# A change to a kernel

A Trainium2 kernel in raw Bass. Each change is traced through the code before it is run; then its result is given, and at the end why.

## The inputs

From the reference program:

~~~python
D_MODEL = 1024
BATCH = 1
SEQ = 256
DEPTH = 2
EPS = 1e-6
D_FF = 2816
CONV_WIDTH = 4
D_RG = D_MODEL // 2
RG_BLOCKS = 8
RG_C = 8.0
ML_HEADS = 4
D_ML = D_MODEL // 2
ML_HEAD_DIM = D_ML // ML_HEADS
ML_CHUNK = 128
D_AB_IN = 2 * D_RG + 4 * D_ML + 2 * ML_HEADS
NSA_HEADS = 16
NSA_GROUPS = 4
NSA_HEAD_DIM = 64
NSA_KV = NSA_GROUPS * NSA_HEAD_DIM
NSA_WIDTH = NSA_HEADS * NSA_HEAD_DIM
CMP_BLOCK = 32
CMP_STRIDE = 16
CMP_HIDDEN = 256
SEL_BLOCK = 64
SEL_TOPN = 8
WINDOW = 256
NSA_QBLOCK = 64
NSA_BRANCHES = 3
D_NSA_IN = NSA_WIDTH + 6 * NSA_KV + NSA_BRANCHES * NSA_HEADS
FORCED_SCORE = 1e6
N_EVEN = (DEPTH + 1) // 2
N_ODD = DEPTH // 2
DEPTH_2 = 1
CTX_LEN = 256
GRID_W = 64
POOL_WINDOWS = (2, 4, 8, 16)
POOL_WIDTH = D_MODEL // 2
POOL_GROUP = POOL_WIDTH // len(POOL_WINDOWS)
RET_HEADS = 4
RET_DK = 128
RET_DV = 256
RET_CHUNK = 128
ROPE_BASE = 10000.0
QK_WIDTH = RET_HEADS * RET_DK
V_WIDTH = RET_HEADS * RET_DV
OFF_POOL = 0
OFF_Q = OFF_POOL + POOL_WIDTH
def setup_inputs(seed=0):
    out = dict(first_inputs(seed))
    for name, value in second_inputs(seed + 1).items():
        if name != "x":
            out[name + "_2"] = value
    return out
def setup_inputs(seed=0):
    import zlib
    import numpy as np
    out = dict(_drawn_inputs(seed))
    spreads = {}
    factors = {'rg_b_r': 27.541,
     'rg_b_i': 8.0,
     'ml_conv_b': 5.144,
     'ml_b_i': 64.0,
     'nsa_pe_k': 8.0,
     'nsa_k_b1': 39.263,
     'nsa_v_b1': 7.943,
     'nsa_b_gate': 4.309,
     'norm_mix_g_2': 7.103,
     'norm_ffn_g_2': 36.376,
     'pool_scale_2': 3.134,
     'ret_norm_g_2': 24.036,
     'final_g_2': 7.757}
    for name, (base, spread) in spreads.items():
        noise = np.random.default_rng([zlib.crc32(name.encode()), seed]).standard_normal(out[name].shape)
        drawn = base * np.exp(spread * noise) if base else spread * noise
        out[name] = __import__('jax').numpy.asarray(drawn.astype(out[name].dtype))
    for name, factor in factors.items():
        out[name] = (out[name] * factor).astype(out[name].dtype)
    return out
~~~

## The kernel

This version passes the check below. Parts that the changes do not touch are left out, as marked.

~~~python
import concourse.bass as bass
from concourse import mybir
import numpy as np
from contextlib import ExitStack
F32 = mybir.dt.float32
F32R = mybir.dt.float32r
U32 = mybir.dt.uint32
ALU = mybir.AluOpType
ACT = mybir.ActivationFunctionType
AX = mybir.AxisListType
P = 128
T = 256
TT = T // P
D = 1024
KD = D // P
# ... lines 16 to 20 left out
RAW, SPLIT = 6, 3
# ... lines 22 to 39 left out
WHOLE = {G_AB + 12, *range(G_NSA + 12, G_NSA + 16), *range(G_SECOND, G_SECOND + 24),
# ... lines 41 to 43 left out
        self.sem, self.base = sem, 0
    def at(self, n):
        return self.sem, n + self.base
# ... lines 47 to 53 left out
class Arena:
    def __init__(self, nc, tag, start, end):
        self.nc, self.tag, self.at, self.end = nc, tag, start, end
    def __call__(self, name, cols, parts=P, dt=F32):
# ... lines 58 to 60 left out
        assert self.at <= self.end, (self.tag, name, self.at, self.end)
        return t[:, :]
def sbuf_plan(nc):
    base = (nc.sbuf_base + 31) // 32 * 32
    end = nc.sbuf_usable_end // 32 * 32
    ring_end = base + (RAW + 2 * SPLIT) * TILE * 4
    keep = end - (3 * 8192 + 3200)
    return base, ring_end, keep, end
class Kernel:
    def __init__(self, nc, dram, out, stages):
        self.nc, self.dram, self.out, self.stages = nc, dram, out, stages
        self.ctx = ExitStack()
        self.base, self.ring_end, self.keep, self.end = sbuf_plan(nc)
# ... lines 74 to 77 left out
        keep = Arena(nc, "keep", self.keep, self.end)
        self.x = keep("x", TT * D).rearrange("p (t d) -> p t d", t=TT)
        self.xw = Arena(nc, "alias", keep.at, keep.at + 8192)("xT", KD * T).rearrange("p (k t) -> p k t", k=KD)
        self.spare_at = keep.at + 8192
        self.xT = tuple(keep(f"xT{n}", KD * T, dt=F32R).rearrange("p (k t) -> p k t", k=KD) for n in ("high", "low"))
        self.ident = keep("ident", P)
        self.gains = keep("gains", 8 * KD).rearrange("p (n k) -> p n k", n=8)
        self.stat = keep("stat", 64)
        self.modT = keep("modT", 48 * 2).rearrange("p (c s) -> p c s", s=2)
        self.gA = keep("gA", 4 * KD).rearrange("p (n k) -> p n k", n=4)
        self.psum = [self.ctx.enter_context(nc.psum_tensor(f"bank{i}", [P, 512], F32)) for i in range(8)]
        self.sems, self.own, self.keeping = {}, [], True
        self.next_load = self.next_high = self.next_low = 0
        self.first, self.tiles = 0, 0
        self.loaded = [self.counter(f"raw_loaded{s}") for s in range(RAW)]
        self.high_done, self.low_done, self.released = self.counters("high_made", "low_made", "tile_released")
# ... lines 94 to 96 left out
    def counter(self, name):
        if name not in self.sems:
            if self.keeping or name.startswith(("nrm_", "ffn_", "add_", "fn_")):
                sem = self.ctx.enter_context(self.nc.semaphore(name))
# ... lines 101 to 111 left out
    def counters(self, *names):
        return [self.counter(n) for n in names]
# ... lines 114 to 116 left out
        at = (n - self.first) % RAW * TILE
        return self.raw[:, at:at + TILE]
    def parts(self, n):
        at = (n - self.first) % SPLIT * TILE
# ... lines 121 to 131 left out
    def make_high(self, act, n, loop=0):
# ... lines 133 to 138 left out
        self.nc.scalar.activation(self.parts(n)[0], self.raw_slot(n), ACT.Copy).then_inc(self.high_done.sem, 1)
    def make_lows(self, pool, used_end):
        end = min(used_end + SPLIT, self.first + self.tiles)
        def low(n, loop=0):
            high, low_ = self.parts(n)
            if n in WHOLE:
                if n > self.first and n - 1 not in WHOLE:
                    pool.wait_ge(self.low_done.sem, n - self.first)
                pool.sem_inc(self.low_done.sem, 1)
                return
            pool.wait_ge(self.high_done.sem, loop + self.highs(n))
            self.nc.gpsimd.tensor_tensor(low_, self.raw_slot(n), high.bitcast(F32), ALU.subtract
                                         ).then_inc(self.low_done.sem, 1)
        n = self.next_low
        while n < end:
            turns = (end - n) // RAW
            if turns >= 2 and not any(n <= i < n + turns * RAW for i in WHOLE):
                with pool.Fori(0, turns) as turn:
                    for s in range(RAW):
                        low(n + s, turn * RAW)
                n += turns * RAW
            else:
                low(n)
                n += 1
        self.next_low = end
    def loads(self, sp, used_end, end=None):
        end = end or min([used_end + SPLIT + RAW, self.first + self.tiles] + [w + RAW for w in WHOLE if w >= used_end])
# ... lines 166 to 175 left out
        while n < end:
            turns = (end - n) // RAW
# ... lines 178 to 185 left out
        self.next_load = max(end, self.next_load)
# ... lines 187 to 192 left out
    def highs_from_psum(self, act, b0, out, filled, made, scale=None, bias=None):
        s_ = self.nc.scalar
        for b in range(KD // 2):
            act.wait_ge(*filled.at(b + 1))
            for k in (2 * b, 2 * b + 1):
                v = self.psum[b0 + b][:, (k % 2) * T:(k % 2 + 1) * T]
                if bias is not None:
                    s_.activation(v, v, ACT.Identity, scale=scale[:, k:k + 1], bias=bias[:, k:k + 1]).then_inc(made.sem, 1)
            if bias is not None:
                act.wait_ge(*made.at(4 * b + 2))
            for k in (2 * b, 2 * b + 1):
                v = self.psum[b0 + b][:, (k % 2) * T:(k % 2 + 1) * T]
                if bias is None and scale is not None:
                    ins = s_.activation(out[0][:, k, :], v, ACT.Copy, scale=scale[:, k:k + 1])
                else:
                    ins = s_.activation(out[0][:, k, :], v, ACT.Copy)
                ins.then_inc(made.sem, 1)
    def lows_from_psum(self, dve, b0, out, made, low, scale=None, bias=None):
        v_ = self.nc.vector
        step = 2 if bias is None else 4
        for b in range(KD // 2):
            dve.wait_ge(*made.at(step * (b + 1)))
            for k in (2 * b, 2 * b + 1):
                v = self.psum[b0 + b][:, (k % 2) * T:(k % 2 + 1) * T]
                h = out[0][:, k, :].bitcast(F32)
                if bias is None and scale is not None:
                    ins = v_.scalar_tensor_tensor(out[1][:, k, :], v, scale[:, k:k + 1], h, ALU.mult, ALU.subtract)
# ... lines 220 to 222 left out
    def norm_parts(self, src, outT, scale, bias, tag, work):
        nc, stat, ps = self.nc, self.stat, self.psum
        ss, rstd = stat[:, 0:TT], stat[:, TT:2 * TT]
        xs, split = work, isinstance(outT, tuple)
        squared, mean, root, scaled, turned, high, evac = self.counters(
            "nrm_squared", "nrm_mean", "nrm_root", "nrm_scaled", "nrm_turned", "nrm_high", "nrm_low")
        def on_act(act):
# ... lines 230 to 237 stand in the diff
            for k in (2, 3, 6, 7):
                act.wait_ge(*turned.at(k // 2 + 1))
                nc.scalar.activation(outT[:, k, :], ps[k // 2][:, (k % 2) * T:(k % 2 + 1) * T], ACT.Identity,
                                     scale=scale[:, k:k + 1],
                                     bias=bias[:, k:k + 1] if bias is not None else 0.0).then_inc(evac.sem, 1)
        def on_dve(dve):
            link = Chain(dve, self.dve_chain)
# ... lines 245 to 254 stand in the diff
            for k in (0, 1, 4, 5):
                dve.wait_ge(*turned.at(k // 2 + 1))
                if bias is not None:
                    nc.vector.tensor_scalar(outT[:, k, :], ps[k // 2][:, (k % 2) * T:(k % 2 + 1) * T], scale[:, k:k + 1],
                                            bias[:, k:k + 1], ALU.mult, ALU.add).then_inc(evac.sem, 1)
# ... lines 260 to 265 stand in the diff
                for k in (2 * b, 2 * b + 1):
                    for t in range(TT):
                        last = nc.tensor.transpose(ps[b][:, (k % 2) * T + t * P:(k % 2) * T + (t + 1) * P],
                                                   xs[:, t, k * P:(k + 1) * P], self.ident)
                last.then_inc(turned.sem, 1)
            pe.wait_ge(*evac.at(KD))
        def end():
            squared.base += TT
            mean.base += 1
            root.base += 1
            scaled.base += TT
            turned.base += KD // 2
# ... lines 278 to 284 stand in the diff
        with nc.Block() as block:
            @block.sync
            def _(sp):
                sp.dma_start(self.x, self.dram["x"].rearrange("(t p) d -> p t d", p=P)).then_inc(here.sem, 16)
                sp.dma_start(self.ident, self.dram["ident"]).then_inc(here.sem, 16)
                sp.dma_start(self.gains, self.dram["gains"].rearrange("p (n k) -> p n k", k=KD)).then_inc(here.sem, 16)
                self.loads(sp, self.first)
                sp.wait_ge(*here.at(48))
            @block.scalar
            def _(act):
                for n in range(SPLIT):
                    self.make_high(act, self.first + n)
            @block.gpsimd
            def _(pool):
                self.make_lows(pool, self.first)
        here.base += 48
    def ffn(self, g0, gain):
        nc, ps = self.nc, self.psum
        work = self.arena(f"ffn{g0}")
        xs = work("xs", TT * D).rearrange("p (t d) -> p t d", t=TT)
# ... lines 305 to 311 stand in the diff
        turned = self.counters("ffn_turned0", "ffn_turned1")
        hready = self.counters("ffn_hT0", "ffn_hT1")
        hhigh, acc = self.counters("ffn_hThigh", "ffn_acc")
        N = FFN_GROUPS
# ... lines 316 to 319 left out
        bank = lambda i, t: ps[2 * (i % 2) + t]
        with nc.Block() as block:
            @block.sync
            def _(sp):
# ... lines 324 to 329 stand in the diff
                norm_pe(pe)
                def gate_up(i, second, loop):
                    n = tile_b(i) if second else tile_a(i)
                    self.need(pe, n, 3 * loop)
                    high, low = self.parts(n)
                    for k in range(4):
                        cut = slice(k * 512, (k + 1) * 512)
                        for t in range(TT):
                            kk = k + 4 * second
                            last = self.product(bank(i, t)[:, :], [x[:, kk, t * P:(t + 1) * P] for x in self.xT],
# ... lines 340 to 379 left out
            def _(act):
                norm_act(act)
# ... lines 382 to 402 left out
            def _(dve):
                norm_dve(dve)
# ... lines 405 to 434 left out
        norm_end()
# ... lines 436 to 439 left out
    def store(self, src):
        nc = self.nc
        (stored,) = self.counters("stored")
        with nc.Block() as block:
            @block.sync
            def _(sp):
                sp.dma_start(self.out[0].rearrange("(t p) d -> p t d", p=P), src).then_inc(stored.sem, 16)
# ... lines 447 to 500 left out
    def ab(self):
        nc, ps, G = self.nc, self.psum, G_AB
# ... lines 503 to 511 left out
        xs = work("xs", TT * D).rearrange("p (t d) -> p t d", t=TT)
# ... lines 513 to 526 left out
        tiny = work("tiny", 96)
        Hn = work("Hn", TT * 4 * 129).rearrange("p (t h d) -> p t h d", t=TT, h=4)
        yT = self.xT
        wif_parts = tuple(work(f"wif{n}", 64, dt=F32R).rearrange("p (k f) -> p k f", f=8) for n in ("high", "low"))
# ... lines 531 to 537 stand in the diff
            def _(sp):
                for dst, name in ((taps.rearrange("p m k -> p (m k)"), "ab_taps"), (cols.rearrange("p n c -> p (n c)"), "ab_cols"),
                                  (wif.rearrange("p k f -> p (k f)"), "ab_if"), (bif, "ab_b"),
                                  (mask, "ab_mask"), (sel, "ab_sel")):
                    sp.dma_start(dst, self.dram[name]).then_inc(small.sem, 16)
                self.loads(sp, G + 12)
            @block.gpsimd
            def _(pool):
                nc.gpsimd.memset(xa[:, :, 0:3], 0.0).then_inc(z.sem, 1)
# ... lines 547 to 552 stand in the diff
                norm_pe(pe)
                for n in range(16):
                    if n >= 4:
                        pe.wait_ge(*freed.at(n - 3))
                    w = self.ring_tile(pe, G, n // 2)
                    self.stationary_cols(ps[n % 4][:, 0:T], w, n % 2, self.xT).then_inc(done.sem, 1)
                    if n % 2:
                        self.give_back(n // 2)
                for n in (16, 18):
                    pe.wait_ge(*freed.at(n - 2))
                    self.moving_cols(pe, [ps[(n + t) % 4][:, :] for t in range(TT)], G, 8 + (n - 16), self.xT, done)
                pe.wait_ge(*freed.at(18))
                pe.wait_ge(*wsplit.at(2))
                for t in range(TT):
                    for k in range(KD):
                        last = self.mm(ps[0][:, 8 * t:8 * t + 8], self.cut(self.xT, slice(None), k, slice(t * P, (t + 1) * P)),
# ... lines 569 to 578 left out
            def _(act):
                norm_act(act)
                act.wait_ge(*small.at(96))
                s_.activation(wif_parts[0], wif, ACT.Copy).then_inc(wsplit.sem, 1)
                for n in range(20):
# ... lines 584 to 586 left out
                    src = ps[n % 4]
                    if n < 4:
                        ins = s_.activation(xa[:, n, 3:], src[:, 0:T], ACT.Copy)
                    elif n < 8:
                        ins = s_.activation(ga[:, n - 4, :], src[:, 0:T], ACT.Gelu_apprx_tanh)
                    elif n < 16:
                        ins = s_.activation(qk[:, n - 8, 3:], src[:, 0:T], ACT.Copy)
                    elif n < 18:
                        ins = s_.activation(v1[:, n - 16, :, 0:128], src[:, :].rearrange("p (h d) -> p h d", h=4), ACT.Copy)
                    else:
                        ins = s_.activation(so[:, n - 18, :], src[:, :], ACT.Sigmoid)
# ... lines 598 to 604 left out
                s_.activation(ifn, ps[0][:, 0:16], ACT.Copy).then_inc(ifs.sem, 1)
# ... lines 606 to 609 left out
            def _(dve):
                norm_dve(dve)
# ... lines 612 to 616 left out
                for m in range(12):
                    src, dst = (xa[:, m, :], xc[:, m, :]) if m < 4 else (qk[:, m - 4, :], qc[:, m - 4, :])
                    dve.wait_ge(*freed.at(m + 1 if m < 4 else m + 5))
                    link(v_.tensor_scalar(dst, src[:, 0:T], taps[:, m, 0:1], taps[:, m, 4:5], ALU.mult, ALU.add))
                    for j in range(1, CONV):
                        ins = v_.scalar_tensor_tensor(dst, src[:, j:j + T], taps[:, m, j:j + 1], dst, ALU.mult, ALU.add)
# ... lines 623 to 625 left out
        norm_end()
# ... lines 627 to 637 left out
        dn, rc, ss, rt = (tiny[:, 48 + 8 * i:56 + 8 * i] for i in range(4))
        gates, sig, lamy, lamc, decays, u2, root, hs, ydone = self.counters(
            "ab_gates", "ab_sig", "ab_lamy", "ab_lamc", "ab_decays", "ab_u2", "ab_root", "ab_hs", "ab_y")
        r1, r3, r4, turned, colsr, mrow, sdone, e1, e2, pready, pv, hn, n1, n2, n3, turn2, yb = self.counters(
# ... lines 642 to 644 left out
        with nc.Block() as block:
# ... lines 646 to 649 left out
            def _(pool):
                self.make_lows(pool, G + 13)
# ... lines 652 to 697 left out
            def _(act):
# ... lines 699 to 712 left out
                for c in range(4):
                    s_.activation(a[:, c, :], r[:, c, :], ACT.Exp, scale=negc[:, c:c + 1])
                    s_.activation(u[:, c, :], r[:, c, :], ACT.Tanh, scale=posc[:, c:c + 1]).then_inc(decays.sem, 1)
                act.wait_ge(*turned.at(1))
                link(s_.activation(aCol, ps[3][:, 0:8], ACT.Copy))
                s_.activation(em, ps[3][:, 8:16], ACT.Exp, scale=-1.0).then_inc(colsr.sem, 1)
# ... lines 719 to 723 left out
                s_.activation(u.rearrange("p c t -> p (c t)"), u.rearrange("p c t -> p (c t)"), ACT.Sqrt
                              ).then_inc(root.sem, 1)
                for h in range(4):
                    act.wait_ge(*pv.at(h + 1))
                    s_.activation(Hn[:, :, h, :], ps[h % 2][:, :].rearrange("p (t n) -> p t n", t=2)[:, :, 0:129],
                                  ACT.Copy).then_inc(hn.sem, 1)
# ... lines 730 to 732 left out
                s_.activation(yT[0][:, 0:4, :], r, ACT.Copy).then_inc(ydone.sem, 1)
                act.wait_ge(*n1.at(1))
                s_.activation(rt, ss, ACT.Sqrt).then_inc(n2.sem, 1)
                act.wait_ge(*turn2.at(1))
                for c in range(4):
                    s_.activation(yT[0][:, 4 + c, :], ps[4 + c // 2][:, (c % 2) * T:(c % 2 + 1) * T], ACT.Copy,
                                  scale=cols[:, 3, c:c + 1]).then_inc(yb.sem, 1)
            @block.vector
            def _(dve):
# ... lines 742 to 785 left out
                dve.wait_ge(*root.at(1))
# ... lines 787 to 802 left out
                v_.tensor_scalar(ss, ss, 1.0 / ML_DH, EPS, ALU.mult, ALU.add).then_inc(n1.sem, 1)
# ... lines 804 to 827 left out
    def add_rows_product(self, g0, tile, actT, kn, end, scale=None):
        nc, ps = self.nc, self.psum
        done, added = self.counters("add_done", "add_added")
        with nc.Block() as block:
            @block.sync
            def _(sp):
                self.loads(sp, end)
# ... lines 835 to 839 left out
            def _(act):
                for n in range(g0 + tile + SPLIT, end + SPLIT):
                    self.make_high(act, n)
            @block.gpsimd
            def _(pool):
                self.make_lows(pool, end)
            @block.vector
            def _(dve):
                dve.wait_ge(*done.at(1))
                for t in range(TT):
                    for half in range(2):
                        xv = self.x[:, t, half * 512:(half + 1) * 512]
                        if scale is None:
# ... lines 853 to 856 left out
    def final_norm(self, name):
# ... lines 858 to 861 left out
        ss = self.stat[:, 0:2]
        here, a_, b_, c_, d_ = self.counters("fn_here", "fn_sq", "fn_mean", "fn_root", "fn_x")
        with nc.Block() as block:
            @block.sync
            def _(sp):
                sp.dma_start(gain, self.dram[name].partition_broadcast(P).rearrange("p a d -> p (a d)")).then_inc(here.sem, 16)
            @block.scalar
            def _(act):
                for t in range(TT):
                    nc.scalar.activation(sq[:, t, :], self.x[:, t, :], ACT.Square, accum_out=ss[:, t:t + 1]).then_inc(a_.sem, 1)
                act.wait_ge(*b_.at(1))
                nc.scalar.activation(ss, ss, ACT.Sqrt).then_inc(c_.sem, 1)
            @block.vector
            def _(dve):
                link = Chain(dve, self.dve_chain)
                dve.wait_ge(*a_.at(2))
                nc.vector.tensor_scalar(ss, ss, 1.0 / D, EPS, ALU.mult, ALU.add).then_inc(b_.sem, 1)
                dve.wait_ge(*c_.at(1))
                link(nc.vector.reciprocal(ss, ss))
                dve.wait_ge(*here.at(16))
                for t in range(TT):
                    nc.vector.scalar_tensor_tensor(self.x[:, t, :], self.x[:, t, :], ss[:, t:t + 1], gain,
                                                   ALU.mult, ALU.mult).then_inc(d_.sem, 1)
                dve.wait_ge(*d_.at(2))
        here.base += 16
# ... lines 887 to 890 left out
    def nsa(self):
        nc, ps, G = self.nc, self.psum, G_NSA
# ... lines 893 to 905 left out
        xs = work("xs", TT * D).rearrange("p (t d) -> p t d", t=TT)
# ... lines 907 to 924 left out
        sums = [work(f"sums{i}", 2) for i in range(4)]
        coef = [work(f"coef{i}", 2) for i in range(4)]
        gw_parts = tuple(work(f"gw{n}", 384, dt=F32R).rearrange("p (k n) -> p k n", k=KD) for n in ("high", "low"))
# ... lines 928 to 934 stand in the diff
            @block.sync
            def _(sp):
                for dst, name in ((w2.rearrange("p k n -> p (k n)"), "nsa_w2"), (pe_, "nsa_pe"), (b1, "nsa_b1"),
# ... lines 938 to 944 left out
            def _(pool):
                g_ = nc.gpsimd
                g_.memset(causal[:, P:T], 0.0).then_inc(z.sem, 1)
                for i in range(2):
# ... lines 949 to 954 stand in the diff
                norm_pe(pe)
                for n in range(20):
                    if n >= 4:
                        pe.wait_ge(*(fd if n % 2 else fa).at((n - 4) // 2 + 1))
                    w = self.ring_tile(pe, G, n // 2)
                    self.stationary_cols(ps[n % 4][:, 0:T], w, n % 2, self.xT).then_inc(done.sem, 1)
# ... lines 961 to 964 left out
                self.moving_cols(pe, [ps[t][:, :] for t in range(TT)], G, 10, self.xT, done)
                pe.wait_ge(*fa.at(10))
                pe.wait_ge(*gsplit.at(2))
                for t in range(TT):
                    for k in range(KD):
                        last = self.mm(ps[2][:, t * 48:(t + 1) * 48], self.cut(self.xT, slice(None), k, slice(t * P, (t + 1) * P)),
# ... lines 971 to 985 left out
            def _(act):
                norm_act(act)
                act.wait_ge(*small.at(16 * 9))
                s_.activation(gw_parts[0], gw, ACT.Copy).then_inc(gsplit.sem, 1)
                for n in range(0, 22, 2):
# ... lines 991 to 993 left out
                    unit(n, lambda o, i: s_.activation(o, i, ACT.Copy))[-1].then_inc(fa.sem, 1)
# ... lines 995 to 998 left out
            def _(dve):
                norm_dve(dve)
# ... lines 1001 to 1015 left out
        norm_end()
# ... lines 1017 to 1023 left out
        (hdone, hb, hready, c2, kready, repl, c4, rready, vbd, cscore, cexp, cpt, cpte, cdone, mxs, csum) = self.counters(
            "cm_hidden", "cm_bias", "cm_gelu", "cm_k2", "cm_kT", "cm_repl", "cm_R", "cm_Rs", "cm_vbd",
            "cm_scores", "cm_exp", "cm_turned", "cm_PT", "cm_out", "cm_max", "cm_scaled")
        with nc.Block() as block:
# ... lines 1028 to 1031 left out
            def _(pool):
                self.make_lows(pool, G + 13)
# ... lines 1034 to 1083 left out
            def _(act):
# ... lines 1085 to 1092 left out
                s_.activation(kcT, ps[6][:, 0:64], ACT.Copy).then_inc(kready.sem, 1)
                act.wait_ge(*c4.at(1))
                s_.activation(R.rearrange("p a d -> p (a d)"), ps[7][:, 0:128], ACT.Copy).then_inc(rready.sem, 1)
                act.wait_ge(*mxs.at(1))
                s2 = Sc.rearrange("p t h n -> p (t h n)")
                s_.activation(s2, s2, ACT.Exp, scale=SC).then_inc(cexp.sem, 1)
                act.wait_ge(*cpt.at(1))
                s_.activation(cPT, ps[6][:, :], ACT.Copy).then_inc(cpte.sem, 1)
# ... lines 1101 to 1155 left out
        with nc.Block() as block:
# ... lines 1157 to 1205 left out
            def _(act):
                def pt(n):
# ... lines 1208 to 1210 left out
                    s_.activation(PT[n % 4], ps[6 + units[n][2]][:, 0:384], ACT.Copy).then_inc(spt.sem, 1)
# ... lines 1212 to 1226 left out
            def _(dve):
# ... lines 1228 to 1249 left out
                for t in range(TT):
                    for a in range(2):
                        v_.tensor_copy(xs[:, t, a * 512:(a + 1) * 512], ps[2 * t + a][:, :]).then_inc(ofin.sem, 1)
# ... lines 1253 to 1284 left out
    def second(self):
        nc, ps, G = self.nc, self.psum, G_SECOND
# ... lines 1287 to 1290 left out
        hcT = tuple(work(f"hcT{n}", 2048, dt=F32R).rearrange("p (k t) -> p k t", k=KD) for n in ("high", "low"))
# ... lines 1292 to 1295 left out
        ctx_in, xs = (early(n, TT * D).rearrange("p (t d) -> p t d", t=TT) for n in ("ctx", "xs"))
# ... lines 1297 to 1312 left out
        rowed, turned = self.counters("s2_rowed", "s2_turned")
        wfb = work("wfb", 16).rearrange("p (s h t) -> p s h t", s=2, h=4)
        small, silu, ada, mods, sfirst, slast = self.counters("s2_small", "s2_silu", "s2_ada", "s2_mods", "s2_lgy", "s2_lg")
        with nc.Block() as block:
            @block.sync
            def _(sp):
# ... lines 1319 to 1323 left out
                sp.dma_start(ctx_in, self.dram["ctx"].rearrange("(t p) d -> p t d", p=P)).then_inc(small.sem, 16)
                self.loads(sp, G + 24, end=G + 30)
            @block.gpsimd
            def _(pool):
                self.make_lows(pool, G + 22)
            @block.scalar
            def _(act):
# ... lines 1331 to 1335 left out
                for j in range(12):
# ... lines 1337 to 1339 left out
                    s_.activation(adarow[j % 2], ps[j % 2][0:2, :], ACT.Copy).then_inc(rowed.sem, 1)
# ... lines 1341 to 1368 left out
            def _(dve):
# ... lines 1370 to 1379 left out
                link(v_.tensor_tensor(self.modT, ps[4][:, 0:96].rearrange("p (c s) -> p c s", s=2),
                                      adab.unsqueeze(2).to_broadcast([P, 48, 2]), ALU.add))
                for n, (part, s, g) in enumerate(((1, 0, 6), (1, 1, 6), (4, 0, 7))):
                    v_.scalar_tensor_tensor(self.gA[:, n, :], self.modT[:, 8 * part:8 * part + 8, s], 1.0,
# ... lines 1384 to 1398 stand in the diff
        with nc.Block() as block:
            @block.sync
            def _(sp):
# ... lines 1402 to 1407 stand in the diff
                npe(pe)
                pairs = units[::2]
                for n, (b, c, _) in enumerate(pairs):
                    if n >= 2:
                        pe.wait_ge(*freed.at(2 * n - 2))
                    self.moving_cols(pe, [ps[(2 * n + t) % 4][:, :] for t in range(TT)], G, 24 + 2 * b, hcT if c else self.xT,
# ... lines 1414 to 1416 left out
            def _(act):
                nact(act)
                for n, (b, c, t) in enumerate(units):
# ... lines 1420 to 1425 left out
                    src, half = ps[n % 4][:, :], slice(((b + 1) % 2) * 512, ((b + 1) % 2) * 512 + 512)
                    if b == 0:
                        ins = s_.activation(pn[:, t, :], src, ACT.Copy)
                    elif b == 1:
                        ins = s_.activation(qkn[:, t, 0:512], src, ACT.Copy)
                    elif b == 2:
                        ins = s_.activation(kc[:, t, :] if c else qkn[:, t, 512:], src, ACT.Copy, scale=KS)
                    elif b < 5:
                        ins = s_.activation((vc if c else vn)[:, t, half], src, ACT.Copy)
                    elif b < 7:
                        ins = s_.activation(gn[:, t, half], src, ACT.Silu)
                    elif b < 9:
                        ins = s_.activation(gp[:, t, half], src, ACT.Sigmoid)
                    else:
                        ins = s_.activation(gr[:, t, half], src, ACT.Sigmoid)
                    ins.then_inc(freed.sem, 1)
            @block.vector
            def _(dve):
                ndve(dve)
        nend()
# ... lines 1446 to 1449 left out
        here, p1, p2, p3, p4, p5 = self.counters("pl_here", "pl_d", "pl_ds", "pl_m", "pl_ms", "pl_out")
# ... lines 1451 to 1455 left out
        with nc.Block() as block:
            @block.sync
            def _(sp):
                sp.dma_start(R0, self.dram["band"]).then_inc(here.sem, 16)
                self.loads(sp, G + 49)
            @block.gpsimd
            def _(pool):
                self.make_lows(pool, G + 49)
            @block.tensor
            def _(pe):
                pe.wait_ge(*here.at(16))
# ... lines 1467 to 1481 left out
            def _(act):
                act.wait_ge(*p1.at(1))
                for b in range(2):
                    ins = s_.activation(dT[:, 2 * b:2 * b + 2, :], ps[b][:, :].rearrange("p (g t) -> p g t", g=2), ACT.Copy)
                ins.then_inc(p2.sem, 1)
                act.wait_ge(*p3.at(1))
                for g in range(4):
                    s_.activation(mT[:, g, :], ps[2 + g // 2][:, (g % 2) * T:(g % 2 + 1) * T], ACT.Copy,
                                  scale=pscale[:, g:g + 1]).then_inc(p4.sem, 1)
# ... lines 1491 to 1507 left out
        for s, n in ((here, 16), (p1, 1), (p2, 1), (p3, 1), (p4, 4), (p5, 1)):
# ... lines 1509 to 1514 left out
        with nc.Block() as block:
# ... lines 1516 to 1518 left out
            def _(act):
# ... lines 1520 to 1523 left out
                for n in range(2):
                    act.wait_ge(*c5_.at(n + 1))
                    for b in range(2):
                        s_.activation(qkT[:, 4 * n + 2 * b:4 * n + 2 * b + 2, :],
                                      ps[4 + 2 * n + b][:, :].rearrange("p (h t) -> p h t", h=2), ACT.Copy).then_inc(c6_.sem, 1)
                act.wait_ge(*c3_.at(1))
                for b in range(4):
                    s_.activation(S[:, b // 2, 2 * (b % 2):2 * (b % 2) + 2, :], ps[b][:, :].rearrange("p (h e) -> p h e", h=2),
                                  ACT.Copy).then_inc(c4_.sem, 1)
# ... lines 1533 to 1568 left out
        with nc.Block() as block:
# ... lines 1570 to 1578 left out
            def _(act):
                act.wait_ge(*here2.at(32))
                for s in range(2):
                    for h in range(4):
                        s_.activation(qd[:, s, h, :], rows_[:, s, :], ACT.Exp, scale=lg[:, 4 * s + h:4 * s + h + 1]).then_inc(d3.sem, 1)
# ... lines 1584 to 1587 left out
                for h in range(4):
                    act.wait_ge(*y_.at(h + 1))
                    s_.activation(yv[:, :, h, :], ps[2 + h % 2][:, :].rearrange("p (t e) -> p t e", t=TT), ACT.Copy).then_inc(ye.sem, 1)
                act.wait_ge(*v1_.at(1))
                s_.activation(mv[:, :, 1], mv[:, :, 1], ACT.Sqrt).then_inc(v2_.sem, 1)
                for k in (2, 3, 6, 7):
                    act.wait_ge(*tn.at(k // 2 + 1))
                    s_.activation(rT[:, k, :], ps[4 + k // 2][:, (k % 2) * T:(k % 2 + 1) * T], ACT.Copy,
                                  scale=rnorm[:, k:k + 1]).then_inc(te.sem, 1)
# ... lines 1597 to 1667 left out
        o1, o2, o3, o4, o5, o6, o7 = self.counters("mo_ret", "mo_merged", "mo_turned", "mo_mT", "mo_g1", "mo_g1s", "mo_out")
        g1 = R0[:, 0:1024]
        mgT = Rh.rearrange("p (k t) -> p k t", k=KD)
        with nc.Block() as block:
            block.sync(lambda sp: self.loads(sp, G + 57))
            block.gpsimd(lambda pool: self.make_lows(pool, G + 57))
# ... lines 1674 to 1689 left out
            def _(act):
                act.wait_ge(*o5.at(1))
                for b in range(2):
                    s_.activation(g1[:, b * 512:(b + 1) * 512], ps[4 + b][:, :], ACT.Copy).then_inc(o6.sem, 1)
                for k in (2, 3, 6, 7):
                    act.wait_ge(*o3.at(k // 2 + 1))
                    s_.activation(mgT[:, k, :], ps[4 + k // 2][:, (k % 2) * T:(k % 2 + 1) * T], ACT.Copy).then_inc(o4.sem, 1)
# ... lines 1697 to 1716 left out
    def peer(self):
        nc, ps, G = self.nc, self.psum, G_SECOND
# ... lines 1719 to 1741 left out
        xs = tmp("xs", TT * D).rearrange("p (t d) -> p t d", t=TT)
        xw = tmp("xw", KD * T).rearrange("p (k t) -> p k t", k=KD)
# ... lines 1744 to 1758 left out
        experts = self.dram["experts"]
        done, freed, here, sdone, sfree, xhigh, xlow = self.counters("pr_done", "pr_freed", "pr_here", "pr_scores", "pr_sfreed",
                                                                    "pr_xhigh", "pr_xlow")
# ... lines 1762 to 1768 stand in the diff
                sp.dma_start(iota, self.dram["iota"]).then_inc(here.sem, 16)
                sp.dma_start(keys, self.dram["stream"][N_TILES]).then_inc(here.sem, 16)
                self.loads(sp, N_TILES)
                sp.wait_ge(*self.released_at(N_TILES - 1))
                for s in range(2):
                    sp.dma_start(xraw[:, s, 0, :], experts[s, :, 0:D]).then_inc(uloaded[s].sem, 16)
# ... lines 1775 to 1780 stand in the diff
                def scores(b):
                    pe.wait_ge(*freed.at(4 * b + 4))
                    if b >= 2:
# ... lines 1784 to 1790 left out
                npe(pe)
                pe.wait_ge(*here.at(32))
                for n in range(16):
                    if n >= 4:
                        pe.wait_ge(*freed.at(n - 3))
                    self.stationary_cols(ps[n % 4][:, 0:T], self.ring_tile(pe, G, 57 + n // 2), n % 2, xw
# ... lines 1797 to 1804 left out
                for t in range(TT):
                    for b, src in enumerate((weight, i1, i2)):
                        rows = src.rearrange("p (t r) k -> p t (r k)", t=TT)[:, t]
# ... lines 1808 to 1810 left out
            def _(act):
                def scores_out(b):
                    for t in range(TT):
                        act.wait_ge(*sdone.at(2 * b + t + 1))
                        s_.activation(sc[:, 8 * b + 4 * t:8 * b + 4 * t + 4, :],
                                      ps[4 + 2 * (b % 2) + t][:, :].rearrange("p (r n) -> p r n", r=4),
                                      ACT.Copy).then_inc(sfree.sem, 1)
                nact(act)
                act.wait_ge(self.counters("nrm_low")[0].sem, self.counters("nrm_low")[0].base + KD)
                s_.activation(self.xT[0], xw, ACT.Copy).then_inc(xhigh.sem, 1)
                for n in range(16):
                    act.wait_ge(*done.at(n + 1))
                    s_.activation(qT[:, n, :], ps[n % 4][:, 0:T], ACT.Copy).then_inc(freed.sem, 1)
# ... lines 1824 to 1829 left out
            def _(dve):
                link = Chain(dve, self.dve_chain)
                def top16(rows, src, spare, values, index):
                    n0 = rows[0]
                    for r in rows:
                        last = v_.max(values[:, r, 0:8], src[:, r - n0, :])
                    link(last)
                    for r in rows:
                        last = v_.max_index(index[:, r, 0:8], values[:, r, 0:8], src[:, r - n0, :])
                    for r in rows:
                        last = v_.match_replace(spare[:, r - n0, :], values[:, r, 0:8], src[:, r - n0, :], -3.0e38)
# ... lines 1841 to 1847 left out
                ndve(dve)
                dve.wait_ge(*xhigh.at(1))
                v_.tensor_tensor(self.xT[1], xw, self.xT[0].bitcast(F32), ALU.subtract).then_inc(xlow.sem, 1)
                dve.wait_ge(*here.at(32))
# ... lines 1852 to 1880 left out
                link(v_.reciprocal(sm, sm))
# ... lines 1882 to 1893 left out
        with nc.Block() as block:
# ... lines 1895 to 1939 left out
            def _(act):
                with act.Fori(0, QUADS // 4) as turn:
                    for b in range(4):
                        act.wait_ge(*wmm.at(turn * 4 + (b + 1)))
                        s_.activation(Wt[:, bass.ds((turn * 4 + b) * 4, 4), :], ps[b][:, :].rearrange("p (t i) -> p t i", t=4),
                                      ACT.Copy).then_inc(wev.sem, 1)
# ... lines 1946 to 1951 left out
        with nc.Block() as block:
# ... lines 1953 to 1989 left out
            def _(act):
                def u_high(n, b, turn):
                    act.wait_ge(*uloaded[b].at(turn * 16 + 16))
                    s_.activation(U[0][:, b, :], xraw[:, b, 0, :], ACT.Copy).then_inc(uh.sem, 1)
                def v_high(n, b, turn):
                    act.wait_ge(*vloaded[b].at(turn * 16 + 16))
                    s_.activation(V[0][:, b, :], xraw[:, b, 1, :], ACT.Copy).then_inc(vh.sem, 1)
# ... lines 1997 to 2019 left out
                for b in range(2):
                    s_.activation(g2[:, b * 512:(b + 1) * 512], ps[b][:, :], ACT.Copy).then_inc(gc.sem, 1)
# ... lines 2022 to 2234 left out
~~~

## The check

Each version is built for the chip and then run in the instruction-level simulator with its race detector on. The run must end, and the outputs must be finite and agree with the reference within bounds. A version can fail by a data race, a semaphore race, a deadlock, NaN or inf, wrong values, a read of memory that it has not written, or a refusal by the build. The simulator fills memory that was never written with NaN and refuses most reads of bytes that still belong to an earlier tile.

## Change 1, to the kernel above

~~~diff
--- before.py
+++ after.py
@@ -230,8 +230,8 @@
             for t in range(TT):
                 nc.scalar.activation(xs[:, t, :], src[:, t, :], ACT.Square,
                                      accum_out=ss[:, t:t + 1]).then_inc(squared.sem, 1)
-            act.wait_ge(*mean.at(1))
-            nc.scalar.activation(rstd, ss, ACT.Sqrt).then_inc(root.sem, 1)
+            act.wait_ge(*root.at(1))
+            nc.scalar.activation(xs[:, 1, :], src[:, 1, :], ACT.Copy, scale=rstd[:, 1:2]).then_inc(scaled.sem, 1)
             if split:
                 self.highs_from_psum(act, 0, outT, turned, high, scale, bias)
                 return
@@ -245,10 +245,7 @@
             dve.wait_ge(*squared.at(TT))
             nc.vector.tensor_scalar(ss, ss, 1.0 / D, EPS, ALU.mult, ALU.add).then_inc(mean.sem, 1)
             dve.wait_ge(*root.at(1))
-            link(nc.vector.reciprocal(rstd, rstd))
-            for t in range(TT):
-                nc.vector.tensor_scalar(xs[:, t, :], src[:, t, :], rstd[:, t:t + 1], None,
-                                        ALU.mult).then_inc(scaled.sem, 1)
+            nc.vector.tensor_scalar(xs[:, 0, :], src[:, 0, :], rstd[:, 0:1], None, ALU.mult).then_inc(scaled.sem, 1)
             if split:
                 self.lows_from_psum(dve, 0, outT, high, evac, scale, bias)
                 return
@@ -260,6 +257,9 @@
                 else:
                     nc.vector.tensor_scalar(outT[:, k, :], ps[k // 2][:, (k % 2) * T:(k % 2 + 1) * T], scale[:, k:k + 1],
                                             None, ALU.mult).then_inc(evac.sem, 1)
+        def on_pool(pool):
+            pool.wait_ge(*mean.at(1))
+            nc.gpsimd.tensor_scalar(rstd, ss, -0.5, None, ALU.pow).then_inc(root.sem, 1)
         def on_pe(pe):
             pe.wait_ge(*scaled.at(TT))
             for b in range(KD // 2):
@@ -278,7 +278,7 @@
             evac.base += KD
             if split:
                 high.base += KD if bias is None else 2 * KD
-        return on_act, on_dve, on_pe, end
+        return on_act, on_dve, on_pool, on_pe, end
     def start(self):
         nc = self.nc
         (here,) = self.counters("start_loaded")
@@ -305,7 +305,7 @@
         sg = [work(f"silu{t}", 256) for t in range(TT)]
         h = [work(f"h{t}", 256) for t in range(TT)]
         hT = [[work(f"hT{t}{n}", 256, dt=F32R) for n in range(2)] for t in range(TT)]
-        norm_act, norm_dve, norm_pe, norm_end = self.norm_parts(
+        norm_act, norm_dve, norm_pool, norm_pe, norm_end = self.norm_parts(
             self.x, self.xT, self.gains[:, gain, :], None, f"ffn{g0}", xs)
         silu = self.counters("ffn_silu0", "ffn_silu1")
         made = self.counters("ffn_h0", "ffn_h1")
@@ -324,6 +324,7 @@
                 self.loads(sp, g0 + FFN_TILES)
             @block.gpsimd
             def _(pool):
+                norm_pool(pool)
                 self.make_lows(pool, g0 + FFN_TILES)
             @block.tensor
             def _(pe):
@@ -531,7 +532,7 @@
         ifn = work("ifn", 16)
         wsplit, ifs, silus = self.counters("ab_wif", "ab_if", "ab_silu")
         small, done, freed, conv, z = self.counters("ab_small", "ab_done", "ab_freed", "ab_conv", "ab_padded")
-        norm_act, norm_dve, norm_pe, norm_end = self.norm_parts(
+        norm_act, norm_dve, norm_pool, norm_pe, norm_end = self.norm_parts(
             self.x, self.xT, self.gains[:, 1, :], None, "ab", xs)
         with nc.Block() as block:
             @block.sync
@@ -547,6 +548,7 @@
                 nc.gpsimd.memset(qk[:, :, 0:3], 0.0).then_inc(z.sem, 1)
                 nc.gpsimd.memset(v1[:, :, :, 128:129], 1.0).then_inc(z.sem, 1)
                 nc.gpsimd.memset(ones, 1.0).then_inc(z.sem, 1)
+                norm_pool(pool)
                 self.make_lows(pool, G + 10)
             @block.tensor
             def _(pe):
@@ -928,7 +930,7 @@
         (gsplit,) = self.counters("nsa_gw")
         small, done, fa, fd, z, gsum = self.counters("nsa_small", "nsa_done", "nsa_freed_act", "nsa_freed_dve",
                                                     "nsa_zero", "nsa_gates")
-        norm_act, norm_dve, norm_pe, norm_end = self.norm_parts(
+        norm_act, norm_dve, norm_pool, norm_pe, norm_end = self.norm_parts(
             self.x, self.xT, self.gains[:, 4, :], None, "nsa", xs)
         UNITS = 23
         with nc.Block() as block:
@@ -949,6 +951,7 @@
                     g_.memset(X[i][:, 4, :], 0.0).then_inc(z.sem, 1)
                     g_.memset(hid[i].rearrange("p c g n -> p (c g n)"), 0.0).then_inc(z.sem, 1)
                 g_.memset(kcT, 0.0).then_inc(z.sem, 1)
+                norm_pool(pool)
                 self.make_lows(pool, G + 12)
             @block.tensor
             def _(pe):
@@ -1384,15 +1387,15 @@
                                             self.gains[:, g, :], ALU.add, ALU.mult).then_inc(mods.sem, 1)
         for s, n in ((silu, 1), (ada, 12), (rowed, 12), (turned, 12), (mods, 3), (sfirst, 1), (slast, 1), (small, 16 * 8)):
             s.base += n
-        nact, ndve, npe, nend = self.norm_parts(ctx_in, hcT, self.gA[:, 1, :], self.modT[:, 0:8, 1], "ctx", xs)
+        nact, ndve, npool, npe, nend = self.norm_parts(ctx_in, hcT, self.gA[:, 1, :], self.modT[:, 0:8, 1], "ctx", xs)
         with nc.Block() as block:
             block.sync(lambda sp: self.loads(sp, G + 24))
-            block.gpsimd(lambda pool: self.make_lows(pool, G + 24))
+            block.gpsimd(lambda pool: (npool(pool), self.make_lows(pool, G + 24)))
             block.scalar(nact)
             block.vector(ndve)
             block.tensor(npe)
         nend()
-        nact, ndve, npe, nend = self.norm_parts(self.x, self.xT, self.gA[:, 0, :], self.modT[:, 0:8, 0], "mixx", xs)
+        nact, ndve, npool, npe, nend = self.norm_parts(self.x, self.xT, self.gA[:, 0, :], self.modT[:, 0:8, 0], "mixx", xs)
         units = [(b, c, t) for b in range(11) for c in ((0, 1) if b in (2, 3, 4) else (0,)) for t in range(TT)]
         NU = len(units)
         done, freed = self.counters("s2_done", "s2_freed")
@@ -1402,6 +1405,7 @@
                 self.loads(sp, G + 46)
             @block.gpsimd
             def _(pool):
+                npool(pool)
                 self.make_lows(pool, G + 46)
             @block.tensor
             def _(pe):
@@ -1762,7 +1766,7 @@
         tk1, tk2, tk3, tk4, tk5, shifted = self.counters("tk_sub", "tk_exp", "tk_ready", "tk_turned", "tk_T", "tk_shifted")
         uloaded = self.counters("ex_u_loaded0", "ex_u_loaded1")
         vloaded = self.counters("ex_v_loaded0", "ex_v_loaded1")
-        nact, ndve, npe, nend = self.norm_parts(self.x, xw, self.gA[:, 2, :], self.modT[:, 24:32, 0], "peer", xs)
+        nact, ndve, npool, npe, nend = self.norm_parts(self.x, xw, self.gA[:, 2, :], self.modT[:, 24:32, 0], "peer", xs)
         with nc.Block() as block:
             @block.sync
             def _(sp):
@@ -1775,6 +1779,7 @@
                     sp.dma_start(xraw[:, s, 1, :], experts[s, :, D:]).then_inc(vloaded[s].sem, 16)
             @block.gpsimd
             def _(pool):
+                npool(pool)
                 self.make_lows(pool, N_TILES)
             @block.tensor
             def _(pe):
~~~

### Trace

1. Hunks in order.
- `on_act`: `mean.at(1)` wait and `Sqrt` into `rstd` go; a `root.at(1)` wait and a Copy into `xs[:, 1, :]` with `scale=rstd[:, 1:2]` come, incrementing `scaled`.
- `on_dve`: reciprocal and the two-trip loop go; one `tensor_scalar` into `xs[:, 0, :]` stays, incrementing `scaled`.
- New `on_pool`: waits `mean`, writes `rstd` from `ss` by `ALU.pow` with -0.5, increments `root`.
- The return becomes a five-tuple.
- ffn: unpacks five, `norm_pool(pool)` before `make_lows`.
- ab: the same, after the memsets.
- nsa: the same, after the memsets ending in `kcT`.
- second: the ctx block calls `npool` in a lambda tuple; the mixx block calls it in `_`.
- peer: unpacks five, `npool(pool)` before `make_lows`.

2. The semaphore chain, taking bases as 0. ACT runs Square for t=0 and t=1, giving `squared` 1 then 2. DVE has `dve.wait_ge(*squared.at(TT))`, threshold 2, then writes `ss` in place and raises `mean` to 1. Pool passes `pool.wait_ge(*mean.at(1))`, writes `rstd`, raises `root` to 1. ACT and DVE both wait `root` at 1. Each then adds one to `scaled`. PE waits `scaled.at(TT)` = 2. The per-call totals are squared 2, mean 1, root 1, scaled 2. These match `squared.base += TT`, `mean.base += 1`, `root.base += 1`, `scaled.base += TT`. On the second norm the thresholds are squared 4, mean 2, root 2, scaled 4, and the increments reach exactly those values.

3. Can different increments meet the wait on `scaled`? Two engines now increment it, in either order. The only wait shown is PE's, for base + 2, and the call makes only two increments, so both halves must be complete. A single increment leaves 1 and opens nothing. `mean` is incremented only by DVE and `root` only by Pool in every call. No threshold is ambiguous.

4. Is the value in `rstd` right? `ss` holds the sum of squares; `nc.vector.tensor_scalar(ss, ss, 1.0 / D, EPS, ALU.mult, ALU.add)` makes mean + 1e-6, which is strictly positive. Raising it to -0.5 gives the reciprocal root, the same quantity as Sqrt then reciprocal. For a mean of 4 it gives 0.5 either way. The old reciprocal must not survive, or the factor would invert; it is gone from `on_dve`. No zero or negative base reaches the power.

5. Is the Pool operand legal? `ss` is `stat[:, 0:TT]` and `rstd` is `stat[:, TT:2 * TT]`; `stat` comes from the `keep` arena, which is SBUF, so the Trainium skill's PSUM page, which bars GpSimd from PSUM, is not touched. Shapes are [128, 2] fp32 on both sides. The call form (one immediate, `None`, one op) is the one the DVE multiply uses, except that the multiply's scalar is `rstd[:, 0:1]` and not an immediate. Whether `pow` is accepted on this engine is something the Trainium skill does not say; this remains a residual risk for the build, with no printed line against it.

6. Do Pool's cores see each other's partial results? The Trainium skill's GPSIMD page warns that consecutive Pool instructions do not order the eight cores against one another when one reads partitions another wrote. Here Pool reads `ss`, written by DVE and guarded by `mean`, and each core writes its own 16 partitions of `rstd`. The preceding memsets in ab and nsa touch other buffers. The readers of `rstd` are on other engines behind `root`, whose increment is attached to the Pool instruction itself.

7. Memory order on `xs`. ACT's Square wrote `xs[:, 0, :]` and `xs[:, 1, :]`. DVE overwrites half 0 after squared → mean → root. ACT overwrites half 1, its own earlier output; is same-engine completion assured? Its `root.at(1)` wait descends from `squared` at 2, so the second Square had finished. The two new writes are disjoint: t=0 covers columns 0..1023 and t=1 covers 1024..2047 of the row. PE transposes `xs[:, t, ...]` only after `scaled` at 2.

8. Does removing `link(nc.vector.reciprocal(...))` leave a hole? It ordered the reciprocal before the DVE scaling. Now DVE reads `rstd[:, 0:1]`, made by Pool, behind `root`. ACT reads `rstd[:, 1:2]` behind the same wait. Unwritten bytes are not read: Pool writes both columns in one instruction. The body of `Chain` is left out; an instance with no call has no increment to wait for.

9. The neighbours on ACT. After the new Copy, the split path enters `highs_from_psum`, which waits `filled.at(b + 1)`, that is `turned`; the other path waits `turned.at(k // 2 + 1)`. `turned` follows `scaled` at 2, which includes ACT's own increment, issued earlier on that queue. Copy with a [P, 1] scale is within what the ScalarE page gives for ACTIVATE.

10. Can Pool block the ring? `make_lows` now starts only after `mean`. `mean` needs ACT's Squares and DVE's scaling. In ffn, ab, nsa, mixx and peer, `norm_act(act)` or `nact(act)` is first among the printed executed ACT calls, before `make_high`-type work. On DVE `norm_dve(dve)`, `ndve(dve)` stand first likewise; in peer the lines ahead are definitions, with 1841 to 1847 left out in the body of `top16`. In the ctx block ACT and DVE have the norm alone. So neither Square nor mean waits on `low_done`. The Pool memsets ahead of `norm_pool` have no printed wait.

11. The first trip: PE in ab, n = 0, needs the ring tile and hence a low. Pool reaches `make_lows` once `mean` has risen, before PE needs `scaled`. `loads` on sync may stall on released tiles, but the norm does not consume a tile. In peer, sync's `released_at(N_TILES - 1)` waits for PE, which waits for the norm; Pool supplies `root` for it first. No cycle closes.

12. Reuse of `stat` across calls. The next ACT Square writes `ss` through `accum_out`. Pool's read of `ss` finished before `root`, which ACT waited on. The next Pool write of `rstd` follows readers whose completions PE collected through `scaled`, and later `mean` descends from later Blocks. `final_norm` reuses `stat[:, 0:2]` only, after the same completion.

13. Are the closures bound to the right call? In second, `npool` is rebound by the mixx call, but only after the ctx Block is closed and `nend()` has run. The tuple in the lambda evaluates `npool(pool)` first, then `make_lows`. All six printed callers unpack five names and call the Pool part once each, so no `root` wait is left without its increment.

14. Weighing. The riskiest new access is the two-engine read of `rstd` with ACT overwriting `xs[:, 1, :]`; `act.wait_ge(*root.at(1))` and `dve.wait_ge(*root.at(1))`, fed by Pool's `then_inc(root.sem, 1)`, close both. The remaining doubt is acceptance of `pow` on Pool. The forecast is that the version passes.

Verdict before the run: it passes the check (chance of passing: 85 in 100).

### Result

The version was refused by the build.

~~~text
AssertionError: tensor_scalar on nc.gpsimd: op0=pow and op1=bypass must each be one of bypass, add, subtract, mult, max, min, is_equal, is_gt, is_ge, is_le, is_lt, the Pool engine's TENSOR_SCALAR op set (neuron-cc: NCC_IXCG966 "Instruction engine check failed (Pool)"; a bit-vector op pair is a Vector-engine-only form there, NCC_IBIR766). not_equal and the bit-vector ops run on nc.vector.tensor_scalar; divide, pow, mod and abs_max on neither engine's tensor_scalar
  line 2076, in <lambda>: steps = [("ffn1a", lambda: k.ffn(G_FFN1A, 0)), ("ab", lambda: k.ab()),
  line 325, in ffn: @block.gpsimd
  line 327, in _: norm_pool(pool)
  line 262, in on_pool: nc.gpsimd.tensor_scalar(rstd, ss, -0.5, None, ALU.pow).then_inc(root.sem, 1)
~~~

## Trying a fix

The build refuses `nc.gpsimd.tensor_scalar(rstd, ss, -0.5, None, ALU.pow)` at line 262 of `on_pool`, reached from `norm_pool(pool)` in `ffn`. `op0=pow` is outside Pool's set, and the message bars pow from Vector's `tensor_scalar` too. Step 5 left exactly this open. The change's new Pool line is the fault; all six callers share it, so one repair in `norm_parts` serves them. The repair needs an inverse root from accepted operations: Sqrt on ACT, then reciprocal on DVE, both in the original. Pool can keep a link in the chain by making the mean, since mult and add are in its set. ACT must then wait for the reciprocal, not only the Sqrt: two increments of `root`, and a base step of 2.

~~~diff
--- before.py
+++ after.py
@@ -231,5 +231,7 @@
                 nc.scalar.activation(xs[:, t, :], src[:, t, :], ACT.Square,
                                      accum_out=ss[:, t:t + 1]).then_inc(squared.sem, 1)
-            act.wait_ge(*root.at(1))
+            act.wait_ge(*mean.at(1))
+            nc.scalar.activation(rstd, ss, ACT.Sqrt).then_inc(root.sem, 1)
+            act.wait_ge(*root.at(2))
             nc.scalar.activation(xs[:, 1, :], src[:, 1, :], ACT.Copy, scale=rstd[:, 1:2]).then_inc(scaled.sem, 1)
             if split:
@@ -244,6 +246,7 @@
             link = Chain(dve, self.dve_chain)
             dve.wait_ge(*squared.at(TT))
-            nc.vector.tensor_scalar(ss, ss, 1.0 / D, EPS, ALU.mult, ALU.add).then_inc(mean.sem, 1)
             dve.wait_ge(*root.at(1))
+            nc.vector.reciprocal(rstd, rstd).then_inc(root.sem, 1)
+            dve.wait_ge(*root.at(2))
             nc.vector.tensor_scalar(xs[:, 0, :], src[:, 0, :], rstd[:, 0:1], None, ALU.mult).then_inc(scaled.sem, 1)
             if split:
@@ -259,6 +262,6 @@
                                             None, ALU.mult).then_inc(evac.sem, 1)
         def on_pool(pool):
-            pool.wait_ge(*mean.at(1))
-            nc.gpsimd.tensor_scalar(rstd, ss, -0.5, None, ALU.pow).then_inc(root.sem, 1)
+            pool.wait_ge(*squared.at(TT))
+            nc.gpsimd.tensor_scalar(ss, ss, 1.0 / D, EPS, ALU.mult, ALU.add).then_inc(mean.sem, 1)
         def on_pe(pe):
             pe.wait_ge(*scaled.at(TT))
@@ -273,5 +276,5 @@
             squared.base += TT
             mean.base += 1
-            root.base += 1
+            root.base += 2
             scaled.base += TT
             turned.base += KD // 2
~~~

Pool now uses only mult and add, both named in the message. The order is Square, Pool mean, Sqrt, reciprocal, then both scalings behind `root` at 2, so neither reads a bare root. The second `root` increment follows DVE's wait for the first, and the base advances by 2. The main risks are the `Chain` object left without a call, whose body is not printed, and a later fault that the build refusal hid. Neither outweighs the closed chain. Chance of passing: 88 in 100.

The patched version passed the check.

The run confirms that `pow` in Pool's `tensor_scalar` was the fault; the patched version was not run on a chip. The patch cures the fault. It keeps the scaling of `xs` split between ACT and DVE, but gives up the inverse root on Pool: Sqrt and reciprocal return to ACT and DVE, and Pool makes only the mean. `dve.wait_ge(*squared.at(TT))` stays, though DVE no longer reads `ss`.

## Why change 1 failed

The rule that decides the case comes from the message: an op of a `tensor_scalar` on `nc.gpsimd` has to be in the Pool engine's own op set for that instruction. Before the change the norm gave Pool no arithmetic: the inverse root was a Sqrt on ACT and a reciprocal on DVE, so the norm asked no engine for `pow`.

On a chip. The build refuses this version, so no program exists and nothing reaches a chip.

The trace in hindsight. Step 5 reached the deciding question and let it go as "a residual risk for the build". It took "The call form (one immediate, `None`, one op) is the one the DVE multiply uses" as support, but the DVE multiply takes `rstd[:, 0:1]` in place of the immediate, carries `ALU.mult` on another engine and shows nothing about `pow` on Pool. Step 14 kept the doubt and still forecast a pass.

What should have weighed: in the printed lines of the kernel before the change, every Pool compute instruction is a `memset` or a `tensor_tensor` with `ALU.subtract`; `ALU.pow` appears nowhere there, and neither does a Pool `tensor_scalar`.

The patched version keeps the two-engine write of `xs` and the wait on `scaled` that steps 3 and 7 describe, and its pass agrees with them; its `root` takes two increments a call instead of one.

To carry over. When arithmetic moves to another engine, check the ALU op against that engine's op set for that exact instruction form: `pow` is refused in `tensor_scalar` on Pool and, by the message, on Vector, while mult and add pass there.
